# A change to a kernel

A Trainium2 kernel in raw Bass. Each change is traced through the code before it is run; then its result is given, and at the end why.

## The inputs

From the reference program:

~~~python
D_MODEL = 1024
BATCH = 1
SEQ = 512
DEPTH = 1
CHUNK = 64
MIX_WIDTH = D_MODEL
GM_WIDTH = MIX_WIDTH // 2
GM_BLOCK = 128
GM_GROUPS = 4
GM_CH = GM_WIDTH // GM_GROUPS
MLA_HEADS = 8
QK_NOPE = 64
QK_ROPE = 32
QK_DIM = QK_NOPE + QK_ROPE
V_DIM = 64
MLA_WIDTH = MLA_HEADS * V_DIM
Q_LORA = 384
KV_LORA = 256
ROPE_THETA = 10000.0
Q_BLOCK = 128
IN_COLS = 2 * GM_WIDTH + Q_LORA + KV_LORA + QK_ROPE
N_EXPERTS = 64
TOP_K = 8
N_GROUPS = 8
TOPK_GROUPS = 4
EXPERT_FF = 256
SHARED_FF = 256
ROUTED_SCALE = 2.5
EXPERT_BLOCK = 8
EPS = 1e-6
kernel_name = "hybrid_gmlp_mla_moe_adaln_trunk"
_drawn_inputs = setup_inputs
def setup_inputs(seed: int = 0) -> dict:
    key = jax.random.key(seed)
    ks = jax.random.split(key, 32)
    L, D = DEPTH, D_MODEL
    def nrm(k, shape, scale):
        return jax.random.normal(k, shape, dtype=jnp.float32) * scale
    def gain(k, shape):
        return 1.0 + 0.02 * jax.random.normal(k, shape, dtype=jnp.float32)
    offset = jax.random.randint(ks[2], (BATCH, 1), 0, 256, dtype=jnp.int32) * CHUNK
    positions = offset + jnp.arange(SEQ, dtype=jnp.int32)[None, :]
    return {
        "x": nrm(ks[0], (BATCH, SEQ, D), 1.0),
        "c": nrm(ks[1], (BATCH, D), 1.0),
        "positions": positions,
        "norm_mix_g": gain(ks[3], (L, D)),
        "norm_ffn_g": gain(ks[4], (L, D)),
        "w_ada": nrm(ks[5], (L, D, 6 * D), 0.5 * D ** -0.5),
        "b_ada": nrm(ks[6], (L, 6 * D), 0.02),
        "w_in": nrm(ks[7], (L, D, IN_COLS), D ** -0.5),
        "gm_ln_g": gain(ks[8], (L, GM_GROUPS, GM_CH)),
        "gm_ln_b": nrm(ks[9], (L, GM_GROUPS, GM_CH), 0.02),
        "gm_ws": nrm(ks[10], (L, GM_GROUPS, GM_BLOCK, GM_BLOCK), GM_BLOCK ** -0.5),
        "gm_bs": gain(ks[11], (L, GM_GROUPS, GM_BLOCK)),
        "q_a_g": gain(ks[12], (L, Q_LORA)),
        "w_q_up": nrm(ks[13], (L, Q_LORA, MLA_HEADS * QK_DIM), Q_LORA ** -0.5),
        "kv_a_g": gain(ks[14], (L, KV_LORA)),
        "w_kv_up": nrm(ks[15], (L, KV_LORA, MLA_HEADS * (QK_NOPE + V_DIM)), KV_LORA ** -0.5),
        "q_norm_g": gain(ks[16], (L, QK_DIM)),
        "k_norm_g": gain(ks[17], (L, QK_DIM)),
        "out_norm_g": gain(ks[18], (L, MIX_WIDTH)),
        "w_out": nrm(ks[19], (L, MIX_WIDTH, D), MIX_WIDTH ** -0.5),
        "w_router": nrm(ks[20], (L, D, N_EXPERTS), D ** -0.5),
        "router_bias": nrm(ks[21], (L, N_EXPERTS), 0.01),
        "w_exp_gate": nrm(ks[22], (L, N_EXPERTS, D, EXPERT_FF), D ** -0.5),
        "w_exp_up": nrm(ks[23], (L, N_EXPERTS, D, EXPERT_FF), D ** -0.5),
        "w_exp_down": nrm(ks[24], (L, N_EXPERTS, EXPERT_FF, D), EXPERT_FF ** -0.5),
        "w_sh_gate": nrm(ks[25], (L, D, SHARED_FF), D ** -0.5),
        "w_sh_up": nrm(ks[26], (L, D, SHARED_FF), D ** -0.5),
        "w_sh_down": nrm(ks[27], (L, SHARED_FF, D), SHARED_FF ** -0.5),
    }
def setup_inputs(seed=0):
    import zlib
    import numpy as np
    out = dict(_drawn_inputs(seed))
    spreads = {}
    factors = {'norm_mix_g': 4.232,
     'gm_ln_g': 27.906,
     'gm_ln_b': 32.392,
     'gm_bs': 23.117,
     'q_a_g': 8.0,
     'kv_a_g': 4.703,
     'q_norm_g': 5.923,
     'k_norm_g': 8.0,
     'out_norm_g': 3.948,
     'norm_ffn_g': 2.926}
    for name, (base, spread) in spreads.items():
        noise = np.random.default_rng([zlib.crc32(name.encode()), seed]).standard_normal(out[name].shape)
        drawn = base * np.exp(spread * noise) if base else spread * noise
        out[name] = __import__('jax').numpy.asarray(drawn.astype(out[name].dtype))
    for name, factor in factors.items():
        out[name] = (out[name] * factor).astype(out[name].dtype)
    return out
~~~

## The kernel

This version passes the check below. Parts that the changes do not touch are left out, as marked.

~~~python
from contextlib import ExitStack
import numpy as np
import concourse.bass as bass
from concourse import mybir
F32 = mybir.dt.float32
F32R = mybir.dt.float32r
I32 = mybir.dt.int32
ALU = mybir.AluOpType
ACT = mybir.ActivationFunctionType
AX = mybir.AxisListType
P = 128
KB = 1024
BIG = 8192.0
LAST = 1024.0
NEG = -1.0e30
EPS = 1e-6
CHUNK = 64
TOP_K = 8
N_GROUPS = 8
TOPK_GROUPS = 4
ROUTED_SCALE = 2.5
ROPE_THETA = 10000.0
TWO_PI = (6.28125, 0.00193500518798828125, float(2 * np.pi - 6.28125 - 0.00193500518798828125))
PI_BELOW = 3.1415925
MAGIC = 1.5 * 2.0 ** 23
def trunk_kernel(nc, a, out):
    S, D = a["x"].shape[1:]
    T = S // P
    C = D // P
    GW = a["gm_ln_g"].shape[1] * a["gm_ln_g"].shape[2]
    GG, GB = a["gm_ws"].shape[1:3]
    QL, KL = a["q_a_g"].shape[1], a["kv_a_g"].shape[1]
    QC, KC = QL // P, KL // P
    QD = a["q_norm_g"].shape[1]
    H = a["w_q_up"].shape[2] // QD
    KVD = a["w_kv_up"].shape[2] // H
    VD = (D - GW) // H
    NOPE = KVD - VD
    ROPE = QD - NOPE
    RH = ROPE // 2
    IN = a["w_in"].shape[2]
    LAT = IN - 2 * GW
    NE, _, FF = a["w_exp_gate"].shape[1:]
    FC = FF // P
    EG = NE // N_GROUPS
    BANK = 512
    ADA = a["w_ada"].shape[2] // BANK
    ADA_FIRST = 4
    ADA_HALF = C // 2
    MAXX = 32
    NSMALL = 9
    TILES = tuple(reversed(range(T)))
    W_ORDER = tuple(range(C // 2, C)) + tuple(range(C // 2))
    scale = float(QD) ** -0.5
    inv_freq = (1.0 / (np.float32(ROPE_THETA) ** (np.arange(0, ROPE, 2, dtype=np.float32) / np.float32(ROPE)))).astype(np.float32)
    h2_dram = nc.dram_tensor("h2_rows", [S, D + NE], F32).ap()
    out_rows = out.rearrange("b s d -> (b s) d")
    with ExitStack() as ctx:
        SLAB = 207 * KB
        ctx.enter_context(nc.sbuf_tensor("slab", [P, SLAB // 4], F32))
        base = nc.sbuf_base - SLAB
        def at(name, kb, shape, dt=F32):
            return nc.alloc_sbuf_tensor_at(name, shape, dt, offset=base + int(kb * KB))
        def sem(name):
            return ctx.enter_context(nc.semaphore(name))
        bank = [ctx.enter_context(nc.psum_tensor(f"bank{i}", [P, BANK], F32)) for i in range(8)]
        x = at("x_sb", 0, [P, T, D])
        mod = at("mod_rows", 16, [P, 6, D])
        SH1, G1, GATE1, SH2, G2, GATE2 = range(6)
        w_u = at("w_u_sb", 40, [P, C, GW])
        w_v = at("w_v_sb", 56, [P, C, GW])
        w_lat = at("w_lat_sb", 72, [P, C, LAT])
        ada_w = [at(f"ada_w{i}", kb, [P, C, BANK]) for i, kb in enumerate((94, 110, 167, 40))]
        h = at("h_sb", 126, [P, T, D])
        hT = at("hT", 143, [P, C, S])
        cbc = at("cbc", 159, [P, C, P])
        gmix = at("gmix", 163, [P, D])
        bias0 = [at(f"bias0_{i}", 163 + 2 * i, [P, BANK]) for i in range(2)]
        u = at("u_sb", 159, [P, T, GW])
        v = at("v_sb", 167, [P, T, GW])
        lat = at("lat_sb", 175, [P, T, LAT])
        w_q = at("w_q_sb", 126, [P, QC, H * QD])
        w_kv = at("w_kv_sb", 135, [P, KC, H * KVD])
        q = at("q_sb", 96, [P, T, H, QD])
        k = at("k_sb", 108, [P, T, H, QD])
        sq = at("sq_sb", 120, [P, 2, H, QD])
        rt = [at(f"rope_t{i}", 120 + 2 * i, [P, T, H, RH]) for i in range(4)]
        vv = at("vv_sb", 72, [P, T, H, VD])
        qT = at("qT", 80, [P, H, S])
        kT = at("kT", 159, [P, H, S])
        w_q_high = at("w_q_high", 80, [P, QC, H * QD], F32R)
        w_q_low = at("w_q_low", 126, [P, QC, H * QD], F32R)
        w_kv_high = [at(f"w_kv_high{i}", kb, [P, H * KVD], F32R) for i, kb in enumerate((159, 89))]
        w_kv_low = at("w_kv_low", 135, [P, KC, H * KVD], F32R)
        latT_high = at("latT_high", 56, [P, QC + KC, S], F32R)
        latT_low = [at(f"latT_low{i}", kb, [P, S], F32R) for i, kb in enumerate((66, 68, 70, 163, 165))]
        assert (QC, KC) == (3, 2)
        NPB = 3
        NSB, NTB = 2, 2
        O_BANK, T_BANK, Y_BANK = 4, 5, 6
        prob = [at(f"prob{i}", 112 + 2 * i, [P, S]) for i in range(NPB)]
        probT = [at(f"probT{i}", 118 + 2 * i, [P, S]) for i in range(NPB)]
        mixed = at("mixed", 143, [P, T, D])
        osq = at("osq", 130, [P, D])
        w_out = at("w_out_sb", 40, [P, C, D])
        w_out_high = [at(f"w_out_high{i}", kb, [P, C // 4, D], F32R) for i, kb in enumerate((96, 104, 175, 134))]
        w_out_low = at("w_out_low", 40, [P, C, D], F32R)
        mixT_high = at("mixT_high", 16, [P, C, P], F32R)
        mixT_low = at("mixT_low", 20, [P, C, P], F32R)
        h2 = at("h2_sb", 143, [P, T, D])
        h2T = at("h2T", 80, [P, C, S])
        w_r = at("w_r_sb", 128, [P, C, NE])
        xtmp = at("xtmp", 130, [P, D])
        gffn = at("gffn", 124, [P, D])
        ws_g = at("ws_g", 159, [P, C, FF])
        ws_u = at("ws_u", 167, [P, C, FF])
        ws_d = at("ws_d", 175.5, [P, FC, D])
        logit = at("logit", 124, [P, T, NE])
        sco = at("sco", 120, [P, T, NE])
        bia = at("bia", 121, [P, T, NE])
        rep = at("rep", 122, [P, T, NE])
        m8 = at("m8", 123, [P, T * N_GROUPS, 8])
        cge = at("cge", 32, [P, T, N_GROUPS, N_GROUPS])
        cgt = at("cgt", 33, [P, T, N_GROUPS, N_GROUPS])
        comb = at("comb", 34, [P, T, NE])
        gsum = at("gsum", 130, [P, T, N_GROUPS])
        gmask = at("gmask", 130.25, [P, T, N_GROUPS])
        gneg = at("gneg", 130.5, [P, T, N_GROUPS])
        grank = at("grank", 130.75, [P, T, N_GROUPS])
        v8 = at("v8", 131, [P, T, 8])
        wsum = at("wsum", 131.25, [P, T])
        zero = at("zero", 131.5, [P, 3 * NE])
        flag = at("flag", 132.25, [P, 3 * NE])
        runs = at("runs", 133, [P, 3 * NE])
        lcol = at("lcol", 33.5, [P, 2])
        lmat = at("lmat", 33.75, [P, 2, MAXX])
        ltmp = at("ltmp", 35, [P, 3 * NE])
        eblk = at("eblk", 32, [P, 2, 3, NE])
        HC = C // 2
        w_gu = [[at(f"w_gu{half}_{i}", 40 + 16 * half + 8 * i, [P, 2, HC, FF]) for i in range(2)] for half in range(2)]
        w_d = [at(f"w_d{i}", kb, [P, FC, D]) for i, kb in enumerate((72, 112))]
        gu_high = [at(f"gu_high{half}", kb, [P, 2, HC, FF], F32R) for half, kb in enumerate((16, 120))]
        gu_low = [at(f"gu_low{half}", kb, [P, 2, HC, FF], F32R) for half, kb in enumerate((24, 102))]
        d_high = at("d_high", 80, [P, FC, D], F32R)
        d_low = at("d_low", 88, [P, FC, D], F32R)
        oute = [at(f"oute{i}", 159 + 4 * i, [P, D]) for i in range(2)]
        pay = at("pay", 96, [P, T, NE, 2])
        selm = at("selm", 100, [P, T, NE])
        posm = at("posm", 101, [P, T, NE])
        onehot = at("onehot", 134, [P, T, P])
        sgate = [at(f"sgate{i}", 136 + i, [P, FF]) for i in range(2)]
        hw = [at(f"hw{i}", 138 + i, [P, FF]) for i in range(2)]
        hwT = at("hwT", 140, [P, FC, P])
        hwT_high = at("hwT_high", 183, [P, FC, P], F32R)
        hwT_low = at("hwT_low", 184, [P, FC, P], F32R)
        xe = [at(f"xe{i}", kb, [P, D + NE]) for i, kb in enumerate((141.75, 146, 167, 171.25))]
        keys = at("keys", 155, [P, 2, 2, NE])
        left = at("left", 156, [P, 2 * P])
        found = at("found", 157, [P, P])
        found_T = at("found_T", 157.5, [P, P])
        later = at("later", 158, [P, NE])
        wts = at("wts", 110, [P, T, NE])
        flip = at("flip", 111, [P, P])
        src_tab = at("src_tab", 111.5, [P, NE], I32)
        xeT_high = [at("xeT_high0", 151, [P, C, P], F32R)]
        xeT_low = [at("xeT_low0", 155, [P, C, P], F32R)]
        place = [186.0]
        def small(name, shape, dt=F32):
            t = at(name, place[0], shape, dt)
            place[0] += -(-int(np.prod(shape[1:])) // 8) / 32
            assert place[0] <= 207, name
            return t
# ... lines 173 to 237 left out
        (s_mm, nmax_ok, exp_ok, pT_tr, pT_ok, av_mm, o_ok, mix_ok, mixT_tr, out_mm,
         x1_ok, h2_ok, st_h2, h2T_tr, h2T_ok, rt_mm, sco_ok, selm_ok, pos_mm, lmat_ok, list_mm,
         list_ok) = (sem(n) for n in (
            "s_mm", "nmax_ok", "exp_ok", "pT_tr", "pT_ok", "av_mm", "o_ok", "mix_ok",
            "mixT_tr", "out_mm", "x1_ok", "h2_ok", "st_h2", "h2T_tr", "h2T_ok", "rt_mm",
            "sco_ok", "selm_ok", "pos_mm", "lmat_ok", "list_mm", "list_ok"))
        flip_set, key_ok, key_tr, found_ok, found_tr, foundT_ok, flip_mm, src_ok, wts_ok, st_w, w_ok, logit_ok, st_h2_last = (sem(n) for n in (
            "flip_set", "key_ok", "key_tr", "found_ok", "found_tr", "foundT_ok", "flip_mm", "src_ok", "wts_ok", "st_w", "w_ok", "logit_ok", "st_h2_last"))
        (sgu_mm, ssilu_ok, shw_ok, shT_tr, shT_ok, sd_mm, sh_ok) = (sem(n) for n in (
            "sgu_mm", "ssilu_ok", "shw_ok", "shT_tr", "shT_ok", "sd_mm", "sh_ok"))
# ... lines 248 to 258 left out
        def num(E, d=0):
            m, r = E
            return r + d if m is None else m * 4 + (r + d)
        def pairs(E, d=0):
            m, r = E
            return r // 2 + 1 + d if m is None else m * 2 + (r // 2 + 1 + d)
        def fours(E):
            m, r = E
            return r // 4 + 1 if m is None else m + (r // 4 + 1)
        def after(E, d):
            return E[0], E[1] + d
        def exists(E):
            return E[0] is not None or E[1] < NE
        def first(E):
            return E[0] is None and E[1] == 0
        def wait(eng, s, value):
            if not isinstance(value, int) or value > 0:
                eng.wait_ge(s, value)
        apart_sem = {"sp": sem("sp_apart"), "pool": sem("pool_apart")}
        def apart(eng, name):
            eng.sem_inc(apart_sem[name], 1)
        HEAD = 4
        def every_expert(eng, step):
            for r in range(HEAD):
                step((None, r))
            with eng.Fori(0, (NE - 2 * HEAD) // 4) as m:
                for r in range(4):
                    step((m, HEAD + r))
            for r in range(NE - HEAD, NE):
                step((None, r))
        def extra_blocks(eng, step):
            eng.wait_ge(list_ok, 2)
            n = eng.value_load(nextra[0:1, 0:1], min_val=0, max_val=MAXX)
            with eng.If(n > 0):
                with eng.Fori(0, n) as i:
                    step(i)
            return n
        def ada_buffer(j):
            return (j, 16) if j < ADA_FIRST else (j % 2, 16 * (j // 2))
        def shared_banks(t):
            return ((3, 2), (3, 2), (4, 5), (4, 5))[t]
        x_dram = a["x"].rearrange("b (t p) d -> p (b t) d", p=P)
        w_ada_v = a["w_ada"][0].rearrange("(p c) n -> p c n", c=C)
        def bcast(ap, n):
            return ap.rearrange("l n -> (l n)").unsqueeze(0).to_broadcast([P, n])
        lat_cuts = [(n0, min(n0 + BANK, LAT)) for n0 in range(0, LAT, BANK)]
        NL = len(lat_cuts)
        V0 = T * NL
        U0 = V0 + T
        NI = T * H
        EXTRA0 = NE // 2
        HW = HC // 2
        block = ctx.enter_context(nc.Block())
        @block.sync
        def _(sp):
# ... lines 314 to 346 left out
            def store_h2(p):
                t = TILES[p]
                sp.wait_ge(h2_ok, p + 1)
                sp.dma_start(h2_dram[t * P:(t + 1) * P, 0:D], h2[:, t]).then_inc(st_h2, 16)
# ... lines 351 to 358 left out
            def load_gate_up(e, i, half):
                for m, w in enumerate(("w_exp_gate", "w_exp_up")):
                    src = a[w][0, bass.ds(e, 1)].rearrange("o (p c) n -> p (o c) n", c=C)[:, half * HC:(half + 1) * HC, :]
                    sp.dma_start(w_gu[half][i][:, m], src).then_inc(ld_gu[half][i], 16)
            def load_down(e, i):
                sp.dma_start(w_d[i][:], a["w_exp_down"][0, bass.ds(e, 1)].rearrange("o (p c) n -> p (o c) n", c=FC)).then_inc(ld_d[i], 16)
            def down_step(E):
                wait(sp, d_low_ok, num(E, -1))
                apart(sp, "sp")
                load_down(num(E), E[1] % 2)
            def step(E):
                for half in range(2):
                    wait(sp, gu_low_ok[half], num(E, -1))
                    apart(sp, "sp")
                    load_gate_up(num(E), E[1] % 2, half)
                if not (E[0] is None and E[1] == 0):
                    down_step(after(E, -1))
            every_expert(sp, step)
            down_step((None, NE - 1))
            def extra(i):
                e = sp.value_load(list_i[0:1, bass.ds(i, 1)], min_val=0, max_val=NE - 1)
                sp.wait_ge(d_mm, i + NE)
                apart(sp, "sp")
                load_gate_up(e, 0, 0)
                load_gate_up(e, 0, 1)
                load_down(e, 0)
# ... lines 385 to 389 left out
        def _(pool):
# ... lines 391 to 421 left out
            pool.wait_ge(h2_ok, T)
            pool.dma_start(h2_dram[TILES[-1] * P:(TILES[-1] + 1) * P, 0:D], h2[:, TILES[-1]]).then_inc(st_h2_last, 16)
            pool.wait_ge(selm_ok, 1)
            pool.affine_select(out=flip[:], in_=ones[:], compare_op=ALU.is_equal, fill=0.0, base=1 - P, pattern=[[1, P]], channel_multiplier=1).then_inc(flip_set, 1)
            pool.iota(eblk[:, 0], pattern=[[0, 3], [1, NE]], base=0, channel_multiplier=0, allow_small_or_imprecise_dtypes=True)
            pool.iota(eblk[:, 1], pattern=[[P, 3], [0, NE]], base=P, channel_multiplier=0, allow_small_or_imprecise_dtypes=True).then_inc(pool_step, 1)
            pool.wait_ge(st_h2, 16 * (T - 1))
            pool.wait_ge(st_h2_last, 16)
            last_row = pool.to_reg(S - 1)
            def gather(rows, i):
                apart(pool, "pool")
                pool.indirect_dma_start(xe[i][:], None, h2_dram, bass.IndirectOffsetOnAxis(ap=rows, axis=0),
                                        bounds_check=last_row, oob_is_err=False).then_inc(ld_xe[i], 16)
            def scatter(rows, i):
                apart(pool, "pool")
                pool.indirect_dma_start(out_rows, bass.IndirectOffsetOnAxis(ap=rows, axis=0), oute[i][:], None,
                                        bounds_check=last_row, oob_is_err=False, compute_op=ALU.add).then_inc(st_y, 16)
# ... lines 439 to 443 left out
            for e in range(3):
                if e == 2:
                    pool.wait_ge(sgu_mm, T)
                gather(src_tab[:, e:e + 1], e)
            for s, t in enumerate(TILES):
                pool.wait_ge(sh_ok, s + 1)
                pool.dma_start(out_rows[t * P:(t + 1) * P, :], x[:, t]).then_inc(st_x, 16)
# ... lines 451 to 462 left out
            def extra(i):
                pool.wait_ge(idx_ok, i + 1)
                gather(src_x[:], 0)
                pool.wait_ge(oute_ok, i + (NE + 1))
                pool.wait_ge(st_y, i * 16 + 16 * NE)
                scatter(src_x[:], 0)
            extra_blocks(pool, extra)
        @block.tensor
        def _(pe):
            def three_passes(dst, xh, xl, wh, wl, start, stop):
                pe.matmul(dst, xh, wh, start=start, stop=False)
                pe.matmul(dst, xh, wl, start=False, stop=False)
                return pe.matmul(dst, xl, wh, start=False, stop=stop)
# ... lines 476 to 478 left out
            def ada_sum(j):
                pe.wait_ge(acc_ok, j + 1)
                if j < ADA_FIRST:
                    pe.matmul(bank[j % 2][:], ones[:], acc[j % 2][:], start=False, stop=True).then_inc(ada_mm, 1)
                    return
                pe.wait_ge(mod_ok, j - 1)
                pe.matmul(bank[j % 2][:], ones[:], acc[j % 2][:], start=True, stop=True).then_inc(ada_mm, 1)
# ... lines 486 to 499 left out
            def h_transposes(t):
                pe.wait_ge(h_ok, t + 1)
                for half in range(2):
                    i = 2 * t + half
                    if i >= 2:
                        pe.wait_ge(hT_ok, i - 1)
                    for c4 in range(4):
                        last = pe.transpose(bank[6 + half][:, c4 * P:(c4 + 1) * P], h[:, t, half * 4 + c4::C], ident[:])
                    last.then_inc(hT_tr, 1)
            def projection(i, t, w, n0, n1):
                if i >= 4:
                    pe.wait_ge(proj_ok, i - 3)
                for c in range(C):
                    last = pe.matmul(bank[2 + i % 4][:, 0:n1 - n0], hT[:, c, t * P:(t + 1) * P], w[:, c, n0:n1], start=(c == 0), stop=(c == C - 1))
                last.then_inc(proj_mm, 1)
# ... lines 515 to 539 left out
            HQ, HK = H // 2 * QD, H // 2 * KVD
# ... lines 541 to 555 left out
            def head_transposes(s, src):
                pe.wait_ge(qk_ok, s + 1)
                for t in range(T):
                    for half in range(2):
                        i = s * 2 * T + 2 * t + half
                        if i >= 4:
                            pe.wait_ge(qkT_ok, i - 3)
                        for hh in range(4):
                            last = pe.transpose(bank[2 + i % 4][0:QD, hh * P:(hh + 1) * P], src[:, t, half * 4 + hh, :], ident[:])
                        last.then_inc(qkT_tr, 1)
# ... lines 566 to 573 left out
            def scores(i):
                p, hd = divmod(i, H)
                t = TILES[p]
                if i >= NSB:
                    pe.wait_ge(exp_ok, i - NSB + 1)
                pe.matmul(bank[i % NSB][:, 0:(t + 1) * P], qT[0:QD, hd, t * P:(t + 1) * P], kT[0:QD, hd, 0:(t + 1) * P], start=True, stop=True).then_inc(s_mm, 1)
            def prob_transposes(i):
                t = TILES[i // H]
                pe.wait_ge(exp_ok, i + 1)
                if i >= NTB:
                    pe.wait_ge(pT_ok, i - NTB + 1)
                for kb in range(t + 1):
                    last = pe.transpose(bank[NSB + i % NTB][:, kb * P:(kb + 1) * P], prob[i % NPB][:, kb * P:(kb + 1) * P], ident[:])
                last.then_inc(pT_tr, 1)
            def weighted_values(i):
                p, hd = divmod(i, H)
                t = TILES[p]
                pe.wait_ge(pT_ok, i + 1)
                if hd == 0 and p:
                    pe.wait_ge(o_ok, p)
                for kb in range(t + 1):
                    last = pe.matmul(bank[O_BANK][:, hd * VD:(hd + 1) * VD], probT[i % NPB][:, kb * P:(kb + 1) * P], vv[:, kb, hd, :], start=(kb == 0), stop=(kb == t))
                last.then_inc(av_mm, 1)
            def mixed_transposes(p, half):
                if half == 0:
                    pe.wait_ge(mix_ok, p + 1)
                    if p:
                        pe.wait_ge(mixT_low_ok, 2 * p)
                    if p >= 2:
                        pe.wait_ge(logit_ok, p - 1)
                else:
                    pe.wait_ge(mixT_low_ok, 2 * p + 1)
                for n, c in enumerate(W_ORDER[half * 4:half * 4 + 4]):
                    last = pe.transpose(bank[T_BANK][:, n * P:(n + 1) * P], mixed[:, TILES[p], c::C], ident[:])
                last.then_inc(mixT_tr, 1)
            def out_projection(p, g0, g1):
# ... lines 610 to 622 left out
            def h2_transposes(p, half):
                if half == 0:
                    pe.wait_ge(h2_ok, p + 1)
                    pe.wait_ge(mixT_low_ok, 2 * min(p + 2, T))
                    if p == T - 1:
                        pe.wait_ge(logit_ok, p)
                else:
                    pe.wait_ge(h2T_ok, 2 * p + 1)
                for c4 in range(4):
                    last = pe.transpose(bank[T_BANK][:, c4 * P:(c4 + 1) * P], h2[:, TILES[p], half * 4 + c4::C], ident[:])
                last.then_inc(h2T_tr, 1)
            def router(p):
                t = TILES[p]
                pe.wait_ge(ld["wr"], 16)
                pe.wait_ge(h2T_ok, 2 * p + 2)
                for c in range(C):
                    last = pe.matmul(bank[T_BANK][:, 0:NE], h2T[:, c, t * P:(t + 1) * P], w_r[:, c, :], start=(c == 0), stop=(c == C - 1))
                last.then_inc(rt_mm, 1)
            OUT_CUTS = (0, 3, 6, 9, 12, 2 * C)
            def between_heads(p, hd):
                if p >= 1:
                    if hd in (1, 2):
                        mixed_transposes(p - 1, hd - 1)
                    if hd >= 3:
                        out_projection(p - 1, OUT_CUTS[hd - 3], OUT_CUTS[hd - 2])
                if p >= 2:
                    if hd in (4, 5):
                        h2_transposes(p - 2, hd - 4)
                    if hd == 6:
                        router(p - 2)
# ... lines 653 to 669 left out
            def shared_gate(s):
                t = TILES[s]
                if s >= 2:
                    pe.wait_ge(shw_ok, s - 1)
                if s == 1:
                    pe.wait_ge(logit_ok, T)
                for c in range(C):
                    pe.matmul(bank[4 + s % 2][:, 0:FF], h2T[:, c, t * P:(t + 1) * P], ws_g[:, c, :], start=(c == 0), stop=(c == C - 1))
            def shared_up(s):
                t = TILES[s]
                for c in range(C):
                    last = pe.matmul(bank[4 + s % 2][:, FF:2 * FF], h2T[:, c, t * P:(t + 1) * P], ws_u[:, c, :], start=(c == 0), stop=(c == C - 1))
                last.then_inc(sgu_mm, 1)
            def shared_gu(s):
                shared_gate(s)
                shared_up(s)
            def shared_hT(t):
                pe.wait_ge(shw_ok, t + 1)
                for j in range(FC):
                    last = pe.transpose(bank[7][:, j * P:(j + 1) * P], hw[t % 2][:, j::FC], ident[:])
                last.then_inc(shT_tr, 1)
            def shared_down(t):
                pe.wait_ge(shT_ok, t + 1)
                if t == 2:
                    pe.wait_ge(shw_ok, T)
                if t in (1, 3):
                    pe.wait_ge(sh_ok, t)
                for m in range(2):
                    for j in range(FC):
                        last = pe.matmul(bank[shared_banks(t)[m]][:], hwT[:, j, :], ws_d[:, j, m * BANK:(m + 1) * BANK], start=(j == 0), stop=(j == FC - 1))
                last.then_inc(sd_mm, 1)
            def indices(e, n):
                pe.wait_ge(oh_ok, n + 1)
                for t in range(T):
                    last = pe.matmul(bank[6][:, 0:2], onehot[:, t, :], pay[:, t, bass.ds(e, 1), :].rearrange("p o c -> p (o c)"), start=(t == 0), stop=(t == T - 1))
                last.then_inc(idx_mm, 1)
            def rows_T(b, loads, n):
                pe.wait_ge(ld_xe[b], loads)
                wait(pe, xe_high_ok, times(n, 2))
                wait(pe, xe_low_ok, times(n, 2))
                for c in range(C):
                    last = pe.transpose(bank[c // 4][:, c % 4 * P:(c % 4 + 1) * P], xe[b][:, c:D:C], ident[:])
                last.then_inc(xeT_tr, 1)
            def gate_up(i, n, before):
                pe.wait_ge(xe_low_ok, times(n, 2) + 2)
                wait(pe, hw_ok, before)
                for half in range(2):
                    pe.wait_ge(gu_low_ok[half], n + 1)
                    for c in range(HC):
                        last = three_passes(bank[2 + i][:], xeT_high[i][:, half * HC + c, :], xeT_low[i][:, half * HC + c, :],
                                            gu_high[half][:, :, c, :], gu_low[half][:, :, c, :], half == 0 and c == 0, half == 1 and c == HC - 1)
                    last.then_inc((gu_mm0, gu_mm)[half], 1)
            def hidden_T(i, n):
                pe.wait_ge(hw_ok, n + 1)
                wait(pe, hwT_low_ok, n)
                for j in range(FC):
                    last = pe.transpose(bank[7][:, j * P:(j + 1) * P], hw[i][:, j::FC], ident[:])
                last.then_inc(hwT_tr, 1)
            def down(n):
                pe.wait_ge(d_low_ok, n + 1)
                pe.wait_ge(hwT_low_ok, n + 1)
                wait(pe, oute_ok, n)
                for m in range(2):
                    cols = slice(m * BANK, (m + 1) * BANK)
                    for j in range(FC):
                        last = three_passes(bank[4 + m][:], hwT_high[:, j, :], hwT_low[:, j, :], d_high[:, j, cols], d_low[:, j, cols], j == 0, j == FC - 1)
                last.then_inc(d_mm, 1)
            def rows_T_of(E):
                rows_T(E[1] % 4, times(fours(E), 16), num(E))
            def gate_up_of(E):
                gate_up(E[1] % 2, num(E), num(E, -1))
# ... lines 741 to 783 left out
            def step(E):
                hidden_T(E[1] % 2, num(E))
                if exists(after(E, 1)) and not first(E):
                    gate_up_of(after(E, 1))
                if exists(after(E, 2)):
                    rows_T_of(after(E, 2))
                down(num(E))
            every_expert(pe, step)
            def extra(i):
                e = pe.value_load(list_i[0:1, bass.ds(i, 1)], min_val=0, max_val=NE - 1)
                n = i + NE
                indices(e, i)
                rows_T(0, i * 16 + 16 * (NE // 4 + 1), n)
                gate_up(0, n, n)
                hidden_T(0, n)
                down(n)
            extra_blocks(pe, extra)
        @block.scalar
        def _(act):
# ... lines 803 to 825 left out
            def copy_mod(j):
                act.wait_ge(ada_mm, j + 1)
                act.copy(mod[:, j // 2, j % 2 * BANK:(j % 2 + 1) * BANK], bank[j % 2][:]).then_inc(mod_ok, 1)
# ... lines 829 to 833 left out
            def hT_copy(t):
                for half in range(2):
                    act.wait_ge(hT_tr, 2 * t + half + 1)
                    act.copy(hT[:, half * 4:half * 4 + 4, t * P:(t + 1) * P], bank[6 + half][:].rearrange("p (c n) -> p c n", c=4)).then_inc(hT_ok, 1)
# ... lines 838 to 855 left out
            def gelu(dst, i, t):
                act.wait_ge(proj_mm, i + 1)
                act.activation(dst[:, t, :], bank[2 + i % 4][:, 0:GW], ACT.Gelu).then_inc(proj_ok, 1)
# ... lines 859 to 871 left out
            HH = H // 2
# ... lines 873 to 889 left out
            def wout_high(n):
                c = W_ORDER[n]
                act.wait_ge(ld_wout[c // (C // 2)], 16)
                if n == C // 2:
                    act.wait_ge(qkT_tr, 4 * T)
                act.activation(w_out_high[c // 2][:, c % 2], w_out[:, c], ACT.Copy, scale=on_g[:, c:c + 1]).then_inc(wout_high_ok, 1)
# ... lines 896 to 907 left out
            def exponential(i):
                p, hd = divmod(i, H)
                t = TILES[p]
                act.wait_ge(nmax_ok, i + 1)
                if i >= NPB:
                    act.wait_ge(pT_tr, i - NPB + 1)
                act.activation(prob[i % NPB][:, 0:(t + 1) * P], bank[i % NSB][:, 0:(t + 1) * P], ACT.Exp, bias=nmax[:, t, hd:hd + 1],
                               accum_out=den[:, t, hd:hd + 1]).then_inc(exp_ok, 1)
            def prob_copy(i):
                t = TILES[i // H]
                act.wait_ge(pT_tr, i + 1)
                if i >= NPB:
                    act.wait_ge(av_mm, i - NPB + 1)
                act.copy(probT[i % NPB][:, 0:(t + 1) * P], bank[NSB + i % NTB][:, 0:(t + 1) * P]).then_inc(pT_ok, 1)
            def mixed_high(p, half):
                act.wait_ge(mixT_tr, 2 * p + half + 1)
                if p:
                    act.wait_ge(out_mm, 2 * p)
                act.copy(mixT_high[:, half * 4:half * 4 + 4, :], bank[T_BANK][:].rearrange("p (c n) -> p c n", c=4)).then_inc(mixT_high_ok, 1)
            def h2T_copy(p, half):
                t = TILES[p]
                act.wait_ge(h2T_tr, 2 * p + half + 1)
                act.copy(h2T[:, half * 4:half * 4 + 4, t * P:(t + 1) * P], bank[T_BANK][:].rearrange("p (c n) -> p c n", c=4)).then_inc(h2T_ok, 1)
            def logits(p):
                act.wait_ge(rt_mm, p + 1)
                act.copy(logit[:, TILES[p]], bank[T_BANK][:, 0:NE]).then_inc(logit_ok, 1)
            def between_heads(p, hd):
                if p == 0 and hd < C // 2:
                    wout_high(C // 2 + hd)
                if p >= 1 and hd in (1, 2):
                    mixed_high(p - 1, hd - 1)
                if p >= 2:
                    if hd in (4, 5):
                        h2T_copy(p - 2, hd - 4)
                    if hd == 6:
                        logits(p - 2)
# ... lines 944 to 960 left out
            def shared_silu(t):
                act.wait_ge(sgu_mm, t + 1)
                if t >= 2:
                    act.wait_ge(shw_ok, t - 1)
                act.activation(sgate[t % 2][:], bank[4 + t % 2][:, 0:FF], ACT.Silu).then_inc(ssilu_ok, 1)
            def shared_hT_copy(t):
                act.wait_ge(shT_tr, t + 1)
                if t:
                    act.wait_ge(sd_mm, t)
                act.copy(hwT[:], bank[7][:, 0:FC * P].rearrange("p (j n) -> p j n", j=FC)).then_inc(shT_ok, 1)
            def gate_up_high(half, i, loads, n):
                act.wait_ge(ld_gu[half][i], loads)
                wait(act, (gu_mm0, gu_mm)[half], n)
                for m in range(2):
                    act.copy(gu_high[half][:, m], w_gu[half][i][:, m]).then_inc(gu_high_ok[half], 1)
            def down_high(i, loads, n):
                act.wait_ge(ld_d[i], loads)
                wait(act, d_mm, n)
                for m in range(2):
                    act.copy(d_high[:, m], w_d[i][:, m]).then_inc(d_high_ok, 1)
            def row_weights(E):
                b = E[1] % 4
                act.wait_ge(ld_xe[b], times(fours(E), 16))
                act.copy(slots[b][:, 1:2], xe[b][:, bass.ds(num(E, D), 1)]).then_inc(w_ok, 1)
            def rows_high(i, n):
                act.wait_ge(xeT_tr, n + 1)
                for m in range(2):
                    act.copy(xeT_high[i][:, m * HC:(m + 1) * HC, :], bank[m][:].rearrange("p (c n) -> p c n", c=HC)).then_inc(xe_high_ok, 1)
            def silu(i, n, free):
                act.wait_ge(gu_mm, n + 1)
                wait(act, hw_ok, free)
                act.activation(sgate[i][:], bank[2 + i][:, 0:FF], ACT.Silu).then_inc(silu_ok, 1)
            def hidden_high(n):
                act.wait_ge(hwT_tr, n + 1)
                wait(act, d_mm, n)
                act.copy(hwT_high[:], bank[7][:, 0:FC * P].rearrange("p (j n) -> p j n", j=FC)).then_inc(hwT_high_ok, 1)
            def gate_up_high_of(half, E):
                gate_up_high(half, E[1] % 2, times(pairs(E), 32), num(E))
            def down_high_of(E):
                down_high(E[1] % 2, times(pairs(E), 16), num(E))
            def rows_high_of(E):
                if not (E[0] is None and E[1] < 2):
                    act.wait_ge(gu_mm, num(E, -1))
                row_weights(E)
                rows_high(E[1] % 2, num(E))
# ... lines 1006 to 1040 left out
            def extra(i):
                n = i + NE
                gate_up_high(0, 0, i * 32 + 32 * (EXTRA0 + 1), n)
                gate_up_high(1, 0, i * 32 + 32 * (EXTRA0 + 1), n)
                down_high(0, i * 16 + 16 * (EXTRA0 + 1), n)
                rows_high(0, n)
                silu(0, n, n)
                hidden_high(n)
            extra_blocks(act, extra)
        @block.vector
        def _(dve):
            steps = [0]
            def link(ins):
                steps[0] += 1
                ins.then_inc(dve_step, 1)
                dve.wait_ge(dve_step, steps[0])
# ... lines 1057 to 1145 left out
                t, s = divmod(i, 2)
                dve.wait_ge(sq_ok, i + 1)
                dve.tensor_reduce(qkss[:, s, t, :], sq[:, s], AX.X, ALU.add).then_inc(ssq_ok, 1)
            dve.wait_ge(qstd_ok, 1)
            link(dve.reciprocal(qkss[:], qkss[:]))
            dve.wait_ge(trig_ok, 2)
            dve.wait_ge(ssq_ok, 2 * T)
            for s, (z, gain) in enumerate(((q, qn_g), (k, kn_g))):
                for t in range(T):
                    last = dve.tensor_tensor(z[:, t], z[:, t], qkss[:, s, t, :].unsqueeze(2).to_broadcast([P, H, QD]), ALU.mult)
                link(last)
                for t in range(T):
                    last = dve.tensor_tensor(z[:, t], z[:, t], gain[:].unsqueeze(1).to_broadcast([P, H, QD]), ALU.mult)
                link(last)
                z1, z2 = z[:, :, :, NOPE:NOPE + RH], z[:, :, :, NOPE + RH:QD]
                cb = cos[:].unsqueeze(2).to_broadcast([P, T, H, RH])
                sb_ = sin[:].unsqueeze(2).to_broadcast([P, T, H, RH])
                dve.tensor_tensor(rt[0][:], z1, cb, ALU.mult)
                dve.tensor_tensor(rt[1][:], z2, sb_, ALU.mult)
                dve.tensor_tensor(rt[2][:], z1, sb_, ALU.mult)
                link(dve.tensor_tensor(rt[3][:], z2, cb, ALU.mult))
                dve.tensor_tensor(z1, rt[0][:], rt[1][:], ALU.subtract)
                dve.tensor_tensor(z2, rt[2][:], rt[3][:], ALU.add).then_inc(qk_ok, 1)
                dve.wait_ge(qk_ok, s + 1)
            dve.wait_ge(proj_ok, U0 + T)
            for g in range(GG):
                dve.wait_ge(gate_mm, g + 1)
                dve.scalar_tensor_tensor(mixed[:, :, g * P:(g + 1) * P], bank[(7, 0, 1, 6)[g]][:].rearrange("p (t n) -> p t n", t=T), bsT[:, g:g + 1],
                                         u[:, :, g * P:(g + 1) * P], ALU.add, ALU.mult).then_inc(gate_ok, 1)
            def row_max(i):
                p, hd = divmod(i, H)
                t = TILES[p]
                dve.wait_ge(s_mm, i + 1)
                link(dve.memset(bank[i % NSB][0:CHUNK, t * P + CHUNK:(t + 1) * P], NEG))
                dve.tensor_reduce(nmax[:, t, hd:hd + 1], bank[i % NSB][:, 0:(t + 1) * P], AX.X, ALU.max, negate=True).then_inc(nmax_ok, 1)
            def rsqrt_mean(col, n):
                k = col.shape[1]
                y, sq, half = root[:, 0:k], root_sq[:, 0:k], root_half[:, 0:k]
                link(dve.tensor_scalar(col, col, 1.0 / n, EPS, ALU.mult, ALU.add))
                dve.tensor_scalar(half, col, -0.5, None, ALU.mult)
                link(dve.tensor_scalar(y.bitcast(I32), col.bitcast(I32), -0.5, float(0x5F375A86), ALU.mult, ALU.add))
                for step in range(3):
                    link(dve.tensor_tensor(sq, y, y, ALU.mult))
                    link(dve.tensor_tensor(sq, sq, half, ALU.mult))
                    link(dve.scalar_tensor_tensor(y if step < 2 else col, sq, 1.5, y, ALU.add, ALU.mult))
            def square_sum(p, s):
                part_of = mixed[:, TILES[p], s * GW:(s + 1) * GW]
                return dve.tensor_tensor_reduce(osq[:, s * GW:(s + 1) * GW], part_of, part_of, 1.0, 0.0, ALU.mult, ALU.add, oss[:, TILES[p], s:s + 1])
            def outputs(p):
                t = TILES[p]
                dve.wait_ge(av_mm, (p + 1) * H)
                link(dve.reciprocal(den[:, t, :], den[:, t, :]))
                dve.tensor_tensor(mixed[:, t, GW:D].rearrange("p (h d) -> p h d", h=H), bank[O_BANK][:].rearrange("p (h d) -> p h d", h=H),
                                  den[:, t, :].unsqueeze(2).to_broadcast([P, H, VD]), ALU.mult).then_inc(o_ok, 1)
                dve.wait_ge(o_ok, p + 1)
                link(square_sum(p, 1))
                rsqrt_mean(oss[:, t, :], GW)
                for s in range(2):
                    last = dve.tensor_scalar(mixed[:, t, s * GW:(s + 1) * GW], mixed[:, t, s * GW:(s + 1) * GW], oss[:, t, s:s + 1], None, ALU.mult)
                last.then_inc(mix_ok, 1)
            def wout_lower(n):
                c = W_ORDER[n]
                dve.wait_ge(wout_high_ok, n + 1)
                dve.scalar_tensor_tensor(w_out_low[:, c], w_out[:, c], on_g[:, c:c + 1], w_out_high[c // 2][:, c % 2].bitcast(F32), ALU.mult, ALU.subtract).then_inc(wout_ok, 1)
            def mixed_low(p, half):
                dve.wait_ge(mixT_high_ok, 2 * p + half + 1)
                dve.tensor_tensor(mixT_low[:, half * 4:half * 4 + 4, :], bank[T_BANK][:].rearrange("p (c n) -> p c n", c=4),
                                  mixT_high[:, half * 4:half * 4 + 4, :].bitcast(F32), ALU.subtract).then_inc(mixT_low_ok, 1)
            def residual(p):
                t = TILES[p]
                for m in range(2):
                    i = 2 * p + m
                    cols = slice(m * BANK, (m + 1) * BANK)
                    dve.wait_ge(out_mm, i + 1)
                    dve.tensor_tensor(xtmp[:, cols], bank[Y_BANK + m][:], mod[:, GATE1, cols], ALU.mult).then_inc(x1_ok, 1)
                    dve.wait_ge(x1_ok, i + 1)
                    link(dve.tensor_tensor(x[:, t, cols], x[:, t, cols], xtmp[:, cols], ALU.add))
            def norm2(p):
                t = TILES[p]
                link(dve.tensor_tensor_reduce(h2[:, t], x[:, t], x[:, t], 1.0, 0.0, ALU.mult, ALU.add, ss[:, t:t + 1]))
                rsqrt_mean(ss[:, t:t + 1], D)
                link(dve.scalar_tensor_tensor(h2[:, t], x[:, t], ss[:, t:t + 1], mod[:, G2], ALU.mult, ALU.mult))
                dve.tensor_tensor(h2[:, t], h2[:, t], mod[:, SH2], ALU.add).then_inc(h2_ok, 1)
            def second_gain():
                dve.wait_ge(ld["gffn"], 16)
                dve.wait_ge(mod_ok, ADA)
                dve.scalar_tensor_tensor(mod[:, G2], mod[:, G2], 1.0, gffn[:], ALU.add, ALU.mult).then_inc(g2_ok, 1)
                dve.wait_ge(g2_ok, 1)
            def between_heads(p, hd):
                if p == 0:
                    wout_lower(hd)
                if p >= 1:
                    if hd == 0:
                        outputs(p - 1)
                    if hd in (1, 2):
                        mixed_low(p - 1, hd - 1)
                if p == 1 and hd == 3:
                    second_gain()
                if p >= 2:
                    if hd == 2:
                        residual(p - 2)
                    if hd == 3:
                        norm2(p - 2)
                if hd == 6:
                    link(square_sum(p, 0))
            dve.wait_ge(gate_ok, GG)
            row_max(0)
            for i in range(NI):
                if i + 1 < NI:
                    row_max(i + 1)
                between_heads(*divmod(i, H))
            outputs(T - 1)
            mixed_low(T - 1, 0)
            mixed_low(T - 1, 1)
            residual(T - 2)
            norm2(T - 2)
            residual(T - 1)
            norm2(T - 1)
            dve.wait_ge(sco_ok, 1)
            dve.wait_ge(st_h2, 16 * (T - 1))
            dve.wait_ge(h2T_tr, 2 * T)
            link(dve.tensor_tensor(bia[:], sco[:], rbias[:].unsqueeze(1).to_broadcast([P, T, NE]), ALU.add))
            for i in range(T * N_GROUPS):
                t, g = divmod(i, N_GROUPS)
                last = dve.max(m8[:, i, :], bia[:, t, g * EG:(g + 1) * EG])
            link(last)
            link(dve.tensor_tensor(gsum[:].rearrange("p t g -> p (t g)"), m8[:, :, 0], m8[:, :, 1], ALU.add))
            other = gsum[:].unsqueeze(2).to_broadcast([P, T, N_GROUPS, N_GROUPS])
            own = gsum[:].unsqueeze(3).to_broadcast([P, T, N_GROUPS, N_GROUPS])
            dve.tensor_tensor(cgt[:], other, own, ALU.is_gt)
            link(dve.tensor_tensor(cge[:], other, own, ALU.is_ge))
            link(dve.tensor_tensor(cge[:], cge[:], gtri[:].unsqueeze(1).to_broadcast([P, T, N_GROUPS, N_GROUPS]), ALU.mult))
            link(dve.tensor_tensor(cge[:], cge[:], cgt[:], ALU.max))
            link(dve.tensor_reduce(grank[:], cge[:], AX.X, ALU.add))
            link(dve.tensor_scalar(gmask[:], grank[:], float(TOPK_GROUPS) - 0.5, None, ALU.is_lt))
            link(dve.tensor_scalar(gneg[:], gmask[:], 1.0, -NEG, ALU.subtract, ALU.mult))
            ge = lambda z: z[:].rearrange("p t (g e) -> p t g e", g=N_GROUPS)
            eb = lambda z: z[:].unsqueeze(3).to_broadcast([P, T, N_GROUPS, EG])
            link(dve.tensor_tensor(ge(bia), ge(bia), eb(gmask), ALU.mult))
            link(dve.tensor_tensor(ge(bia), ge(bia), eb(gneg), ALU.add))
            for t in range(T):
                last = dve.max(v8[:, t, :], bia[:, t, :])
            link(last)
            for t in range(T):
                last = dve.match_replace(rep[:, t, :], v8[:, t, :], bia[:, t, :], 4.0 * NEG)
            link(last)
            dve.tensor_tensor(selm[:], rep[:], bia[:], ALU.not_equal).then_inc(selm_ok, 1)
            dve.wait_ge(selm_ok, 1)
            dve.tensor_tensor(keys[:].rearrange("p s h e -> p h s e"), selm[:].rearrange("p (h s) e -> p h s e", h=2),
                              backward[:].rearrange("p (h s) -> p h s", h=2).unsqueeze(3).to_broadcast([P, 2, 2, NE]), ALU.mult).then_inc(key_ok, 1)
            link(dve.tensor_tensor(comb[:], selm[:], sco[:], ALU.mult))
            link(dve.tensor_reduce(wsum[:], comb[:], AX.X, ALU.add))
            link(dve.reciprocal(wsum[:], wsum[:]))
            dve.scalar_tensor_tensor(wts[:], comb[:], ROUTED_SCALE, wsum[:].unsqueeze(2).to_broadcast([P, T, NE]), ALU.mult, ALU.mult).then_inc(wts_ok, 1)
            dve.wait_ge(wts_ok, 1)
            def shared_hidden(t):
                dve.wait_ge(ssilu_ok, t + 1)
                if t >= 2:
                    dve.wait_ge(shT_tr, t - 1)
                dve.tensor_tensor(hw[t % 2][:], bank[4 + t % 2][:, FF:2 * FF], sgate[t % 2][:], ALU.mult).then_inc(shw_ok, 1)
            def shared_out(t):
                dve.wait_ge(sd_mm, t + 1)
                for m in range(2):
                    last = dve.tensor_tensor(xtmp[:, m * BANK:(m + 1) * BANK], bank[shared_banks(t)[m]][:], mod[:, GATE2, m * BANK:(m + 1) * BANK], ALU.mult)
                link(last)
                dve.tensor_tensor(x[:, TILES[t]], x[:, TILES[t]], xtmp[:], ALU.add).then_inc(sh_ok, 1)
                dve.wait_ge(sh_ok, t + 1)
            iota_b = iota[:].unsqueeze(1).to_broadcast([P, T, P])
            def one_hot(slots):
                dve.tensor_tensor(onehot[:], slots.to_broadcast([P, T, P]), iota_b, ALU.is_equal).then_inc(oh_ok, 1)
            def index_rows(n):
                dve.wait_ge(idx_mm, n + 1)
                dve.tensor_scalar(src_x[:], bank[6][:, 0:1], BIG, None, ALU.add)
                dve.tensor_copy(slots[0][:], bank[6][:, 0:2]).then_inc(idx_ok, 1)
            def lowered(low, whole, high):
                return dve.tensor_tensor(low, whole, high.bitcast(F32), ALU.subtract)
            def gate_up_low(half, i, n):
                wait(dve, (gu_mm0, gu_mm)[half], n)
                for m in range(2):
                    dve.wait_ge(gu_high_ok[half], times(n, 2) + (m + 1))
                    last = lowered(gu_low[half][:, m], w_gu[half][i][:, m], gu_high[half][:, m])
                last.then_inc(gu_low_ok[half], 1)
            def down_low(i, n):
                wait(dve, d_mm, n)
                for m in range(2):
                    dve.wait_ge(d_high_ok, times(n, 2) + (m + 1))
                    last = lowered(d_low[:, m], w_d[i][:, m], d_high[:, m])
                last.then_inc(d_low_ok, 1)
            def rows_low(i, n):
                for m in range(2):
                    dve.wait_ge(xe_high_ok, times(n, 2) + (m + 1))
                    lowered(xeT_low[i][:, m * HC:(m + 1) * HC, :], bank[m][:].rearrange("p (c n) -> p c n", c=HC), xeT_high[i][:, m * HC:(m + 1) * HC, :]).then_inc(xe_low_ok, 1)
            def hidden(j, i, n):
                dve.wait_ge(silu_ok, n + 1)
                wait(dve, hwT_tr, n + (-1))
                dve.scalar_tensor_tensor(hw[i][:], bank[2 + i][:, FF:2 * FF], slots[j][:, 1:2], sgate[i][:], ALU.mult, ALU.mult).then_inc(hw_ok, 1)
            def hidden_low(n):
                wait(dve, d_mm, n)
                dve.wait_ge(hwT_high_ok, n + 1)
                lowered(hwT_low[:], bank[7][:, 0:FC * P].rearrange("p (j n) -> p j n", j=FC), hwT_high[:]).then_inc(hwT_low_ok, 1)
            def out_copy(i, n, stores):
                dve.wait_ge(d_mm, n + 1)
                wait(dve, st_y, stores)
                for m in range(2):
                    cols = slice(m * BANK, (m + 1) * BANK)
                    last = dve.tensor_tensor(oute[i][:, cols], bank[4 + m][:], mod[:, GATE2, cols], ALU.mult)
                last.then_inc(oute_ok, 1)
            def gate_up_low_of(half, E):
                gate_up_low(half, E[1] % 2, num(E))
            def rows_low_of(E):
                if not (E[0] is None and E[1] < 2):
                    dve.wait_ge(gu_mm, num(E, -1))
                rows_low(E[1] % 2, num(E))
            dve.wait_ge(key_tr, 1)
            for r in range(P // 8):
                best = found[:, 8 * r:8 * r + 8]
                now = bank[0][:, 0:2 * P] if r == 0 else left[:]
                ins = dve.max(best, now)
                if r == P // 8 - 1:
                    ins.then_inc(found_ok, 1)
                    break
                link(ins)
                link(dve.match_replace(left[:], best, now, 0.0))
                if r == 3:
                    shared_hidden(0)
                if r == 7:
                    shared_hidden(1)
                if r == 11:
                    shared_out(0)
            dve.wait_ge(found_tr, 1)
            dve.tensor_copy(found_T[:], bank[1][:, 0:P]).then_inc(foundT_ok, 1)
            shared_hidden(2)
            dve.wait_ge(flip_mm, 1)
            dve.wait_ge(foundT_ok, 1)
            link(dve.scalar_tensor_tensor(later[:], found_T[:, 0:NE], 0.0, bank[1][:, P:P + NE], ALU.is_equal, ALU.mult))
            link(dve.tensor_tensor(later[:], later[:], found_T[:, 0:NE], ALU.add))
            dve.tensor_scalar(src_tab[:], later[:], -1.0, LAST, ALU.mult, ALU.add).then_inc(src_ok, 1)
            shared_out(1)
            gate_up_low_of(0, (None, 0))
            gate_up_low_of(1, (None, 0))
            shared_hidden(3)
# ... lines 1387 to 1454 left out
def times(n, by):
    return n * by
def kernel(**inputs):
    import concourse.bacc as bacc
    from concourse.bass_utils import run_bass_kernel_spmd
    nc = bacc.Bacc("TRN2", target_bir_lowering=False, num_devices=1)
    arrays = {f"in_{name}": np.ascontiguousarray(v) for name, v in inputs.items()}
    aps = {name: nc.dram_tensor(f"in_{name}", inputs[name].shape, mybir.dt.from_np(arrays[f"in_{name}"].dtype), kind="ExternalInput").ap() for name in inputs}
    out = nc.dram_tensor("out", inputs["x"].shape, F32, kind="ExternalOutput").ap()
    trunk_kernel(nc, aps, out)
    r = run_bass_kernel_spmd(nc, [arrays], core_ids=[0])
    return r.results[0]["out"]
~~~

## The check

Each version is built for the chip and then run in the instruction-level simulator with its race detector on. The run must end, and the outputs must be finite and agree with the reference within bounds. A version can fail by a data race, a semaphore race, a deadlock, NaN or inf, wrong values, a read of memory that it has not written, or a refusal by the build. The simulator fills memory that was never written with NaN and refuses most reads of bytes that still belong to an earlier tile.

## Change 1, to the kernel above

~~~diff
--- before.py
+++ after.py
@@ -49,7 +49,7 @@
     ADA_HALF = C // 2
     MAXX = 32
     NSMALL = 9
-    TILES = tuple(reversed(range(T)))
+    TILES = tuple(range(T))
     W_ORDER = tuple(range(C // 2, C)) + tuple(range(C // 2))
     scale = float(QD) ** -0.5
     inv_freq = (1.0 / (np.float32(ROPE_THETA) ** (np.arange(0, ROPE, 2, dtype=np.float32) / np.float32(ROPE)))).astype(np.float32)
@@ -1263,6 +1263,7 @@
             norm2(T - 1)
             dve.wait_ge(sco_ok, 1)
             dve.wait_ge(st_h2, 16 * (T - 1))
+            dve.wait_ge(st_h2_last, 16)
             dve.wait_ge(h2T_tr, 2 * T)
             link(dve.tensor_tensor(bia[:], sco[:], rbias[:].unsqueeze(1).to_broadcast([P, T, NE]), ALU.add))
             for i in range(T * N_GROUPS):
~~~

### Trace

1. Hunk one: `TILES` changes from (3,2,1,0) to (0,1,2,3). It touches every printed use of `TILES[...]`, among them score, probability and output extents, `mixed`, `h2`, `h2T`, `logit`, `x`, the DRAM rows stored, and `nmax`/`den` columns. Hunk two: the vector engine gains `dve.wait_ge(st_h2_last, 16)` before the routing work.

2. Attention extents. `scores(i)` writes `bank[i % NSB][:, 0:(t + 1) * P]`. Trip i=0 is now t=0, 128 columns; i=16 is t=2, 384 columns; i=31 is t=3, 512 columns, exactly one bank. `row_max` writes NEG on partitions 0:64: columns 64:128 for t=0, 448:512 for t=3, always inside the scores. Exp, transposes and copies use the same t for the same i, so no read exceeds its write. Closed.

3. Does a growing extent break slot reuse? Exp i=3 waits `pT_tr` 1; at i=31 it waits 29, so transpose 28 has left prob slot 1. The copy at i=31 waits `av_mm` 29. Scores 31 wait `exp_ok` 30, covering exponential 29 on bank 1. The guards count heads, not columns. Closed by those waits.

4. Are q, k and v ready for the new first tile? Old i=0 read `kT[..., 0:512]` and `vv` tiles 0 to 3; new i=0 reads only tile 0 of each. The setup waits are left out. For `qT`, new i=0 reads tile 0 while old i=0 read tile 3. `head_transposes` handles q (s=0), all tiles, before k (s=1), and k tile 3 was needed by old i=0, so a count reaching it covers q tile 0. The hidden wait itself cannot be inspected.

5. Does the larger last pass meet an overlay? It now reads all of `kT` (159 to 175 KB), `vv` (72 to 80), and 2 KB of each prob slot. `ws_g` and `ws_u` cover four whole heads each, and old tile 0 already read part of every head in the last pass. `w_d[0]` covers all of 72 to 80, including vv tile 0, which the old last pass read. Thus whole-buffer loads already needed the last-pass reads finished. Their hidden waits are not printed. `bia`, `rep` and `m8` lie on probT slots, but the vector engine passed `outputs(T - 1)`, waiting `av_mm` 32, first.

6. `h2T` shares 80 to 96 with `qT`. In p=2, `h2T_copy(0, ...)` writes columns 0:128, while scores read qT columns 256:384 (or 384:512 when running ahead). Tile 0 queries ended in pass 0. In the final copies tile 3 is overwritten after attention finished. Closed.

7. `h2` overlays `mixed` per tile. `norm2(p)` follows `residual(p)`, which waits `out_mm` 2p+2, downstream of the tile's mixed transposes. The tile written and the tile released are both `TILES[p]`. Closed.

8. Routing overlays: h2 tile 3 occupies 155 to 159 KB. `keys` is 155 to 156, `left` 156 to 157, `found` 157 to 157.5, `found_T` 157.5 to 158, `later` 158 to 158.25. Formerly tile 3 was stored first, under `st_h2`. Now `TILES[-1]` is 3, stored by Pool: `h2[:, TILES[-1]]).then_inc(st_h2_last, 16)`. Can `keys` overwrite it in flight? The old wait of 48 on `st_h2` would not cover it. The added wait for 16 does: the Trainium skill (DMA: Bandwidth & Descriptors) states that the full 16 means all data landed. The other reader, the PE transpose, is covered by `h2T_tr` 8. Closed.

9. Can the new wait hang? Pool issues the store after `h2_ok` 4, which `norm2(3)` increments before the vector engine reaches the wait, and before Pool's own `selm_ok` wait. Pool lines 391 to 421 are left out, but they do not depend on the tile order as far as shown. `st_h2_last` gets one DMA of 16, so one wait value has one source. No cycle appears.

10. Gathers overwrite h2 tiles 0 and 1 (`xe[0]`, 141.75 to 146; `xe[1]`, 146 to 150.25). Pool waits `st_h2` 48 and `st_h2_last` 16 first, and `selm_ok` follows all h2 transposes. Columns 0:D of the DRAM rows are complete for the same reason. Closed.

11. Shared expert: s=0 reads h2T of tile 0, s=3 that of tile 3; `shared_out`, stores and `TILES[s]` agree. `logit`, `selm` and `backward` are indexed by natural tile in printed lines, so row numbers do not permute. Banks depend on s only.

12. Weighing: the riskiest access is the write to `keys` over h2 tile 3, closed by `dve.wait_ge(st_h2_last, 16)`. Remaining risk sits in hidden setup and load waits. The forecast is a pass.

Verdict before the run: it passes the check (chance of passing: 89 in 100).

### Result

The version passed the check. It also gave the right result on a Trainium2 chip.

## Why change 1 passed

A near version failed with a data race:

~~~text
RaceCondition: Single-core race (core 0)
WRITE(keys_164) without proper synchronization with prior op READ(h2_sb_106) that updates st_h2_last to 16, but this WRITE only waited on st_h2_last >= 0. The prior op is SDMA packets on SWDGE queue 0 (qPoolDynamic) engines 0,1,2,3,4,5,6,7,8,9,10,11,12,13,14,15 (#0 on engine 0).
Prior Instruction I-594 :  PL DMACopy wait:S[h2_ok]>=4 out=[dt.float32@h2_rows_set+417792:[[1088, 128], [1, 1024]]] in=[dt.float32@h2_sb_106_set+3072:[[4096, 128], [1, 1024]]] queue=qPoolDynamic mode=Copy oob_is_err=True cce_op=AluOpType.bypass single_packet=False ant_dge_precooked=False  update:S[st_h2_last]+=16
[cut]
~~~

From that version to this one:

~~~diff
--- before.py
+++ after.py
@@ -1264,4 +1264,5 @@
             dve.wait_ge(sco_ok, 1)
             dve.wait_ge(st_h2, 16 * (T - 1))
+            dve.wait_ge(st_h2_last, 16)
             dve.wait_ge(h2T_tr, 2 * T)
             link(dve.tensor_tensor(bia[:], sco[:], rbias[:].unsqueeze(1).to_broadcast([P, T, NE]), ALU.add))
~~~

The easiest place to break is the reuse of `h2` bytes by `keys`. `h2` starts at 143 KB with 4 KB per tile, so tile 3 is 155 to 159 KB. `keys` starts at 155 and takes 1 KB. With `TILES` ascending, `TILES[-1]` is 3, and Pool stores that tile under `st_h2_last`. `dve.wait_ge(st_h2, 16 * (T - 1))` counts 48 from the other three stores and says nothing about this one.

The added `dve.wait_ge(st_h2_last, 16)` stands before the vector engine's write of `keys`. The DMA skill page states that only the full 16 means all the data landed, so the source has been read by then. `dve.wait_ge(h2T_tr, 2 * T)` covers the PE reads.

The near version lacks just that line. Its message names the pair: `WRITE(keys_164)` against the I-594 read of `h2_sb_106` at offset 3072 elements, which is tile 3, with `st_h2_last` waited only to 0. In the kernel before the change tile 3 was first in `TILES`, so its store fell under the `st_h2` wait of 48; the last tile was 0, at 143 to 147 KB, clear of `keys`.

The rule comes from code and message: before an engine overwrites a buffer that a DMA still reads, that DMA must be known complete, here through a wait on its own semaphore.

The trace in hindsight. The forecast was right. Step 8 decided it: it places `keys` on tile 3, sees that 48 on `st_h2` does not cover Pool's store, and closes with the added wait. The near run confirms that pair. Recounted: `keys` 155 to 156, tile 3 155 to 159, `h2T_tr` 8, `pT_tr` 29 and `exp_ok` 30 at i=31. Steps 4 and 5 rested on left-out setup and load waits, and step 9 partly on left-out Pool lines; the pass, in the simulator and on the chip for the result, settles those doubts for this version.

To carry over. When a processing order is reversed, recompute which slice comes last and which semaphore its store raises, then check that every engine that later overwrites those bytes knows that store complete, here through a wait on that semaphore to its full count, or on a signal downstream of such a wait.
